# A change to a kernel

A Trainium2 kernel in Tile. Each change is traced through the code before it is run; then its result is given, and at the end why.

## The inputs

From the reference program:

~~~python
D_MODEL = 1024
BATCH = 1
SEQ = 256
DEPTH = 1
SSD_INNER = D_MODEL
SSD_HEAD_DIM = 64
SSD_HEADS = SSD_INNER // SSD_HEAD_DIM
SSD_GROUPS = 4
SSD_STATE = 128
SSD_CHUNK = 128
SSD_CONV = 4
SSD_BC = SSD_GROUPS * SSD_STATE
SSD_CONV_CH = SSD_INNER + 2 * SSD_BC
DT_MIN = 0.001
DT_MAX = 0.1
ATT_HEAD_DIM = 64
ATT_HEADS = D_MODEL // 128
ATT_INNER = ATT_HEADS * ATT_HEAD_DIM
Q_BLOCK = 128
N_GROUPS = 4
EXPERTS_PER_GROUP = 4
N_EXPERTS = N_GROUPS * EXPERTS_PER_GROUP
TOP_K = 2
EXPERT_FF = D_MODEL // 2
IN_SIZES = (SSD_INNER, SSD_CONV_CH, SSD_HEADS, ATT_INNER, ATT_INNER, ATT_INNER, ATT_HEADS, D_MODEL, D_MODEL)
N_IN = sum(IN_SIZES)
N_MOD = 6
DEEPNORM_ALPHA = (2 * DEPTH) ** 0.25
DEEPNORM_BETA = (8 * DEPTH) ** -0.25
LN_EPS = 1e-5
DEPTH_2 = 2
HEAD_DIM = 64
ROPE_THETA = 10000.0
NORM_EPS = 1e-6
QUERY_BLOCK = 128
N_MEM = 256
SWA_HEADS = 8
SWA_KV_HEADS = 2
SWA_WINDOW = 128
NSA_HEADS = 8
NSA_KV_GROUPS = 2
NSA_CMP_BLOCK = 32
NSA_CMP_STRIDE = 16
NSA_SEL_BLOCK = 64
def setup_inputs(seed=0):
    out = dict(first_inputs(seed))
    for name, value in second_inputs(seed + 1).items():
        if name != "x":
            out[name + "_2"] = value
    return out
def setup_inputs(seed=0):
    import zlib
    import numpy as np
    out = dict(_drawn_inputs(seed))
    spreads = {}
    factors = {'b_mod': 3.553,
     'conv_b': 5.441,
     'd_skip': 3.688,
     'ssd_norm_w': 4.55,
     'b_router_group': 6.046,
     'b_router_expert': 8.0,
     'swa_sinks_2': 3.651,
     'nsa_pe_k_2': 8.0,
     'mla_q_norm_2': 3.851,
     'norm_xattn_2': 3.464}
    for name, (base, spread) in spreads.items():
        noise = np.random.default_rng([zlib.crc32(name.encode()), seed]).standard_normal(out[name].shape)
        drawn = base * np.exp(spread * noise) if base else spread * noise
        out[name] = jnp.asarray(drawn.astype(out[name].dtype))
    for name, factor in factors.items():
        out[name] = (out[name] * factor).astype(out[name].dtype)
    return out
~~~

## The kernel

This version passes the check below. Parts that the changes do not touch are left out, as marked.

~~~python
from contextlib import ExitStack, contextmanager
import numpy as np
import concourse.bass as bass
import concourse.tile as tile
from concourse import mybir
F32 = mybir.dt.float32
F32R = mybir.dt.float32r
BF = mybir.dt.bfloat16
I32 = mybir.dt.int32
AF = mybir.ActivationFunctionType
ALU = mybir.AluOpType
AX = mybir.AxisListType
PSUM = bass.MemoryType.PSUM
P = 128
T = 256
D = 1024
NEG = -1e30
ALPHA = 2.0 ** 0.25
LN_EPS = 1e-5
RMS_EPS = 1e-6
FF = 2816
CST = {}
_parts = []
def _add(name, arr):
# ... lines 25 to 27 left out
    _parts.append(arr)
# ... lines 29 to 50 left out
    return u.to_broadcast(shape)
class Build:
    PAGES = {4: 21, 2: 7, 1: 5}
    RAW, HL = 6, 4
    def __init__(self, nc, tc, A, out, dbg=None, stop=None):
# ... lines 56 to 62 stand in the diff
        self.keep = []
    def a(self, kb, name, dt=F32):
        page = self.free[kb].pop(0)
        t = self.pool.tile([P, kb * 256], dt, tag=f"p{kb}_{page}", bufs=1, name=name)
        self.where[id(t)] = (kb, page)
        self.keep.append(t)
        return t
    def f(self, *tiles):
        for t in tiles:
            kb, page = self.where.pop(id(t))
            self.free[kb].append(page)
    def small(self, shape, name, bufs=2):
# ... lines 75 to 79 left out
        elif len(shape) == 4:
            v = v.rearrange("p (a b c) -> p a b c", a=shape[1], b=shape[2])
        return v
    PS = {"lin": 2, "S": 2, "tp": 1, "o": 1, "m": 2}
    def bank(self, tag, name):
        return self.ps.tile([P, 512], F32, tag=tag, bufs=self.PS[tag], name=name)
# ... lines 86 to 88 left out
    def raw(self, src, a, b):
        t = self.wp.tile([P, 2048], F32, tag="raw", bufs=self.RAW, name="raw")
        v = t[:, :a * b]
        self.lastraw = self.nc.sync.dma_start(v.rearrange("p (a b) -> p a b", a=a), src)
        return v
    def wparts(self, rv, b, pages=None):
        if self.behind:
            b0, self.behind = self.behind[0], self.behind[1:]
            with self.after(*b0):
                return self.wparts1(rv, b, pages)
        return self.wparts1(rv, b, pages)
    def wparts1(self, rv, b, pages):
        n = rv.shape[1]
        if pages is not None:
            hi, lo = self.a(4, "pwh", F32R), self.a(4, "pwl", F32R)
            pages += [hi, lo]
            hi, lo = hi[:, :n], lo[:, :n]
            self.nc.scalar.copy(hi, rv)
            self.weng.tensor_sub(lo, rv, hi.bitcast(F32))
# ... lines 108 to 115 stand in the diff
        s = max(1, 1024 // b) * b
        parts = []
        for i in range(0, a * b, s):
            parts += self.wparts(r[:, i:min(i + s, a * b)], b, pages)
        return parts
    def wpages(self, src, a, b):
        r, hi, lo = self.a(4, "pw"), self.a(4, "pwh", F32R), self.a(4, "pwl", F32R)
        self.nc.sync.dma_start(r.rearrange("p (a b) -> p a b", a=a), src)
        self.split(hi, lo, r)
        self.f(r)
        return [(hi[:, j:j + b], lo[:, j:j + b]) for j in range(0, 1024, b)], (hi, lo)
    def mm3(self, out, l, r, start, stop):
        m = self.nc.tensor.matmul
# ... lines 129 to 141 stand in the diff
        if inturn:
            todo.sort(key=lambda j: j[:2])
        for t, k, w in todo:
            self.mm3(ps[t][:, :n], [v[:, t * P:(t + 1) * P] for v in x(k)], w, k == 0, k == KT - 1)
        return ps
    def linS(self, x, KT, W, n0, b):
        ps = [self.bank("lin", f"psA{t}") for t in range(2)]
        used = []
        if isinstance(b, tuple):
            w = [self.wblk(W[:, o:o + 256].rearrange("(k p) n -> p k n", p=P), KT, 256, pages=used) for o in b]
            parts = lambda k: [(j * 256, w[j][k]) for j in range(2)]
            width = 256
        else:
            w = []
            for k0 in range(0, KT, 4):
                kk = min(4, KT - k0)
                w += self.wblk(W[k0 * P:(k0 + kk) * P, n0:n0 + b].rearrange("(k p) n -> p k n", p=P), kk, b, pages=used)
            parts = lambda k: [(0, w[k])]
            width = b
        def step(t, ks):
            n = len(parts(0))
            for j in range(n):
                for k in ks:
# ... lines 165 to 168 left out
                    m(out, xs[0], p[0], start=k == 0 and j == 0, stop=False, skip_group_check=n > 1)
                    m(out, xs[0], p[1], start=False, stop=False, skip_group_check=n > 1)
                    m(out, xs[1], p[0], start=False, stop=k == KT - 1, skip_group_check=n > 1)
        return ps, step, used
    def wB(self, KT, W, n0, r=None):
        return self.wblk(W[:, n0:n0 + 256].rearrange("(k p) n -> p k n", p=P), KT, 256, r)
    def linB(self, x, KT, W, n0, r=None, w=None):
        ps = self.bank("lin", "psB").rearrange("p (a b) -> p a b", a=2)
        w = w or self.wB(KT, W, n0, r)
        for f in range(2):
            for k in range(KT):
                self.mm3(ps[:, f, :], [v[:, f * P:(f + 1) * P] for v in w[k]], x(k), k == 0, k == KT - 1)
        return ps
    def split(self, hi, lo, src):
        return self.nc.scalar.copy(hi, src), self.nc.vector.tensor_sub(lo, src, hi.bitcast(F32))
    def newT(self, KT, name):
        n = (KT + 3) // 4
# ... lines 186 to 189 left out
    def T(self, xT):
        return lambda k: [v.rearrange("p (a b) -> p a b", a=4)[:, k % 4, :] for v in xT[k // 4]]
    def featT(self, src, KT, xT, t):
        s = slice(t * P, (t + 1) * P)
        for i in range(0, KT, 4):
            n = min(4, KT - i)
# ... lines 196 to 199 left out
            self.chain.append(self.split(h, l, pt))
    def rsq(self, src, mul, eps, n, name):
        v = self.small([P, n], name + "v")
        self.nc.gpsimd.tensor_scalar(v, src, float(mul), float(eps), op0=ALU.mult, op1=ALU.add)
# ... lines 204 to 212 left out
    def square(self, sq, n, x, out=None):
        c = slice(n * 512, (n + 1) * 512)
        self.nc.scalar.activation(sq[0][:, c] if out is None else out, x[:, c], AF.Square, accum_out=sq[1][:, n:n + 1])
        if n == 0:
            self.nc.gpsimd.tensor_scalar(sq[2], sq[1][:, 0:1], 1.0 / D, RMS_EPS, op0=ALU.mult, op1=ALU.add)
    def newsq(self):
        return [(self.a(4, "xn"), self.small([P, 2], "ssq"), self.small([P, 1], "sse")) for t in range(2)]
    def rms1(self, sq, r):
        nc = self.nc
        v = self.small([P, 1], "rv")
        nc.gpsimd.tensor_scalar(v, sq[1][:, 1:2], 1.0 / D, sq[2], op0=ALU.mult, op1=ALU.add)
# ... lines 224 to 245 left out
        self.f(g)
        return xT
    def lnstat(self, st, n, x):
        self.laststat = self.nc.vector.bn_stats(st[:, n, :], x[:, n * 512:(n + 1) * 512])
    def newst(self):
# ... lines 251 to 257 stand in the diff
        if st is None:
            st = self.small([P, 2, 6], "bst", 4)
            for n in range(2):
# ... lines 261 to 270 stand in the diff
            then(n)
    def bcast(self, kb, src, name, eng=None):
        n = src.shape[0]
        t = self.a(kb, name)
        (eng or self.nc.gpsimd).dma_start(t[:, :n], src.unsqueeze(0).to_broadcast([P, n]))
        return t
    def smax(self, S, nh, nk, nsink=None, gate=None):
# ... lines 278 to 285 left out
        for h in range(nh):
            le = nc.scalar.activation(pr[:, h, :], S[:, h, :], AF.Exp, bias=nm[:, h:h + 1], accum_out=den[:, h:h + 1])
# ... lines 288 to 298 left out
    def ptile(self, pr, nh, n, eng):
        nc = self.nc
        tp = self.bank("tp", "tp")[:, :nh * n * P].rearrange("p (a b) -> p a b", a=nh)
        for h in range(nh):
            for k in range(n):
                nc.tensor.transpose(tp[:, h, k * P:(k + 1) * P], pr[:, h, k * P:(k + 1) * P], self.ident)
        page = self.a(2, "PT")
        PT = page[:, :nh * n * P].rearrange("p (a b) -> p a b", a=nh)
        if eng == "s":
            nc.scalar.copy(PT, tp)
        else:
            nc.vector.tensor_copy(PT, tp)
        return page, PT
    def attn(self, qk, V, out, first=True, nsink=None, gate=None, swa=False):
# ... lines 313 to 315 left out
        for i, heads in ((0, (0, 1, 2, 3)), (1, (0, 1)), (1, (2, 3))):
            nk = (i + 1) * P
            nh = len(heads)
            S = self.bank("S", "S")[:, :nh * nk].rearrange("p (a b) -> p a b", a=nh)
            qk(S, heads, i, nk)
            if swa and i == 1:
                nc.tensor.matmul(S[:, :, 0:P], self.identb, self.smaskb.rearrange("p (a b) -> p a b", a=2), start=False, stop=False,
                                 skip_group_check=True)
            nc.tensor.matmul(S[:, :, i * P:nk], self.identb, mk(self.cmaskb, nh), start=False, stop=True, skip_group_check=True)
# ... lines 325 to 329 left out
        for h in range(4):
            q = o[(h % 2) * 64:(h % 2) * 64 + 64, h // 2, :]
            P0, P1 = PTs[0, 0][1], PTs[1, h // 2 * 2][1]
            nc.tensor.matmul(q[:, 0:P], V(h, 0), P0[:, h, :], start=first and h < 2, stop=True, skip_group_check=True)
            nc.tensor.matmul(q[:, P:T], V(h, 0), P1[:, h % 2, 0:P], start=False, stop=False, skip_group_check=True)
            nc.tensor.matmul(q[:, P:T], V(h, 1), P1[:, h % 2, P:T], start=False, stop=True, skip_group_check=True)
        for page, _ in PTs.values():
            self.f(page)
        return o
    def qkpairs(self, qT, kbd):
        def qk(S, heads, i, nk):
            for n, p in enumerate(sorted({h // 2 for h in heads})):
                self.nc.tensor.matmul(S[:, 2 * n:2 * n + 2, :], qT(p)[:, i * P:(i + 1) * P], kbd(p)[:, :, 0:nk],
                                      start=n == 0, stop=False, skip_group_check=True)
# ... lines 344 to 346 left out
    def osplit(self, oT, g, o):
        h, l = [v.rearrange("p (a b) -> p a b", a=4)[:, 2 * g:2 * g + 2, :] for v in oT[0]]
        self.split(h, l, o)
    def run(self):
        nc, tc, A = self.nc, self.tc, self.A
        with tc.tile_pool(name="cst", bufs=1) as self.cp, tc.tile_pool(name="w", bufs=2) as self.wp, \
                tc.tile_pool(name="sm", bufs=2) as self.sm, tc.tile_pool(name="pages", bufs=1) as self.pool, \
                tc.tile_pool(name="ps", bufs=1, space=PSUM) as self.ps:
            self.setup()
            self.kx, self.vx = {}, {}
            mT = self.memT(0)
            self.keys(0, mT)
            self.freeT(mT)
# ... lines 360 to 378 left out
    def setup(self):
        nc, A, cp = self.nc, self.A, self.cp
# ... lines 381 to 385 left out
        pt = self.bank("m", "ptc0")
# ... lines 387 to 391 left out
        self.modq = cp.tile([P, 2, 8], F32, name="modq")
# ... lines 393 to 398 left out
        nc, A, cp = self.nc, self.A, self.cp
# ... lines 400 to 406 left out
        pt = self.bank("m", "pt0")
# ... lines 408 to 420 left out
        nc, A, cp = self.nc, self.A, self.cp
# ... lines 422 to 454 left out
        self.late = mp, rr, r1, rd, d8
# ... lines 456 to 468 left out
        pt = self.bank("m", "pt1")
# ... lines 470 to 475 left out
    def after(self, *ins):
        with ExitStack() as e:
            for i in ins:
                e.enter_context(self.tc.issue_after(i.ins))
            yield
    def ropetables(self):
        nc, A, cp, C = self.nc, self.A, self.cp, self.C
# ... lines 483 to 503 left out
        nc.scalar.activation(cs, r, AF.Sin, scale=0.5)
# ... lines 505 to 514 left out
    def modps(self, j, n, acc, late=False):
        ps = self.bank("m", "psmod")
# ... lines 517 to 541 left out
    def mod01(self, j, n):
        acc = self.a(4, "macc")
# ... lines 544 to 555 left out
    def modsteps(self, j):
        acc = self.a(4, "macc")
# ... lines 558 to 567 left out
    def modendq(self, ja):
        j, acc = ja
        ps = self.bank("m", "psmod")
# ... lines 571 to 579 left out
    def modend(self, ja):
        j, acc = ja
# ... lines 582 to 584 left out
    def mod_tm(self, j, dst):
        for n in range(2):
            ps = self.bank("m", "pmod")
            for k in range(4):
                kt = n * 4 + k
                self.nc.tensor.matmul(ps[:, k * P:(k + 1) * P], self.modf[:, j, kt:kt + 1].to_broadcast([P, P]), self.ident,
                                      start=True, stop=True, skip_group_check=True)
            self.nc.scalar.copy(dst[:, n * 512:(n + 1) * 512], ps)
    def modtp(self, xn, i, tag="m"):
        pt = self.bank(tag, "ptr").rearrange("p (k n) -> p k n", k=4)
# ... lines 595 to 598 left out
        pt = self.bank("m", "ptr").rearrange("p (k n) -> p k n", k=4)
# ... lines 600 to 602 left out
    def modT(self, pt, hf, i, js, dve=True):
        for k in range(4):
            kt = i * 4 + k
# ... lines 606 to 610 left out
    def mixer1(self):
        nc, A = self.nc, self.A
        W = A["w_in"][0]
        v4 = lambda t: t.rearrange("p (a b) -> p a b", a=4)
        hT = self.newT(8, "hT")
        xn = [self.a(4, f"xn{t}") for t in range(2)]
# ... lines 617 to 625 left out
        def half(i, eng):
            for t in range(2):
                page = self.a(2, "hf")
                hf = v4(page)
                self.modT(pts[t, i], hf, i, 0, i == 1)
                h, l = [v4(v)[:, :, t * P:(t + 1) * P] for v in hT[i]]
                nc.scalar.copy(h, hf)
                eng.tensor_sub(l, hf, h.bitcast(F32))
                self.f(page)
# ... lines 635 to 666 left out
        nc.scalar.activation(e, az, AF.Exp, scale=-1.0)
# ... lines 668 to 724 left out
        ps = self.linA(x, 8, W, 4112, 512)
# ... lines 726 to 779 left out
        for g in range(4):
# ... lines 781 to 790 left out
            for j in range(2):
                ab = self.bank("S", "ab").rearrange("p (r n) -> p r n", r=2)
                for r in range(2):
                    h = g * 4 + 2 * j + r
                    nc.tensor.matmul(ab[:, r, :], self.ident[:16, h:h + 1].to_broadcast([16, P]), cumT, start=r == 0, stop=False,
                                     skip_group_check=True)
                eAp = self.a(1, "eA")
                eA = eAp.rearrange("p (r l) -> p r l", r=2)
                nc.scalar.activation(eA, ab[:, :, P:T], AF.Exp)
                nc.tensor.matmul(ab, self.identb, self.dmaskb, start=False, stop=True, skip_group_check=True)
# ... lines 801 to 806 left out
                nc.vector.tensor_mul(eA, eA, bc(Cf[:, g, P:T], 1, 2))
                for r in range(2):
                    h = g * 4 + 2 * j + r
                    o = y[r * 64:r * 64 + 64, j, :]
                    nc.tensor.matmul(o[:, 0:P], xdt[0][:, h, :], seg[:, r, 0, :], start=True, stop=True, skip_group_check=True)
                    nc.tensor.matmul(o[:, P:T], xdt[1][:, h, :], seg[:, r, 1, :], start=True, stop=False, skip_group_check=True)
                    nc.tensor.matmul(o[:, P:T], prev[:, 2 * j + r, :], eA[:, r, :], start=False, stop=True, skip_group_check=True)
                self.f(eAp, sgp)
                k = g * 2 + j
                nc.vector.scalar_tensor_tensor(G(k), xbc(k), self.dsk[:, k:k + 1], y[:, j, :], op0=ALU.mult, op1=ALU.add)
# ... lines 817 to 819 left out
        for b in range(4):
            ps = self.linB(x, 8, W, b * 256)
            zlast = nc.scalar.activation(v4(zp[b // 2])[:, 2 * (b % 2):2 * (b % 2) + 2, :], ps, AF.Silu)
        sg = [[self.a(4, f"sg{j}{t}") for t in range(2)] for j in range(2)]
        with self.after(zlast):
            self.ropetables()
        steps = self.modsteps(5)
        def step5():
            nonlocal mod5
            with self.after(self.lastraw):
                mod5 = next(steps)
        mod5 = None
        for j in (1, 0):
            for n in range(2):
                ps = self.linA(x, 8, W, 4632 + j * D + n * 512, 512)
                step5()
                for t in range(2):
                    nc.scalar.activation(sg[j][t][:, n * 512:(n + 1) * 512], ps[t], AF.Sigmoid)
# ... lines 838 to 845 left out
        nc.vector.tensor_reduce(gs, v4(sq[0]).rearrange("p k t -> p t k"), axis=AX.X, op=ALU.add)
        gs1 = self.a(1, "gs1")
        nc.vector.tensor_reduce(gs1, v4(sq[1]).rearrange("p k t -> p t k"), axis=AX.X, op=ALU.add)
        pg = self.bank("m", "pg")
        for t in range(2):
            for n, q in enumerate((gs, gs1)):
                nc.tensor.matmul(pg[:, t:t + 1], q[:, t * P:(t + 1) * P], self.ones[:, 0:1], start=n == 0, stop=n == 1)
        gss = self.small([P, 2], "gss", 1)
        nc.vector.tensor_copy(gss, pg[:, 0:2])
        grs = self.rsq(gss, 1.0 / D, LN_EPS, 2, "grs")
        gT = self.newT(8, "gT")
        for j in range(2):
            for k in range(4):
                nc.vector.tensor_scalar(v4(Gp[j])[:, k, :], v4(Gp[j])[:, k, :], self.ssdw[:, 4 * j + k:4 * j + k + 1], None, op0=ALU.mult)
            self.split(gT[j][0], gT[j][1], Gp[j])
        self.f(*xp, gs, gs1)
        for n in range(2):
            c = slice(n * 512, (n + 1) * 512)
            ps = self.linA(self.T(oT), 4, A["w_att_o"][0], n * 512, 512)
            step5()
            for t in range(2):
                nc.vector.tensor_mul(sg[1][t][:, c], sg[1][t][:, c], ps[t])
        self.freeT(oT)
        for n in range(2):
            c = slice(n * 512, (n + 1) * 512)
            ps = self.linA(self.T(gT), 8, A["w_ssd_o"][0], n * 512, 512, inturn=n == 1)
            step5()
            for t in range(2):
                v = sg[0][t][:, c]
                nc.vector.scalar_tensor_tensor(v, ps[t], grs[:, t:t + 1], v, op0=ALU.mult, op1=ALU.mult)
                nc.vector.tensor_add(sg[1][t][:, c], sg[1][t][:, c], v)
        self.freeT(gT)
        mT = self.newT(8, "mT")
        for t in range(2):
            self.featT(sg[1][t], 8, mT, t)
        c = self.chain[-4:]
        self.behind = [(), (), c[1], c[1]] + [c[3]] * 4
        with self.after(*self.chain[-1]):
            self.mT0 = self.memT(0)
        gt = self.a(4, "gt1")
        self.mod_tm(2, gt)
        g = self.bcast(4, A["ln1_g"][0], "l1g")
        b = self.bcast(4, A["ln1_b"][0], "l1b")
        st = self.newst()
        for n in range(2):
            c = slice(n * 512, (n + 1) * 512)
            ps = self.linA(self.T(mT), 8, A["w_o"][0], n * 512, 512, inturn=True)
            for t in range(2):
                nc.vector.tensor_mul(sg[0][t][:, c], ps[t], gt[:, c])
                nc.vector.scalar_tensor_tensor(sg[0][t][:, c], self.x[t][:, c], ALPHA, sg[0][t][:, c], op0=ALU.mult, op1=ALU.add)
# ... lines 896 to 907 stand in the diff
        o = self.small([P, 2, 4], name, 1)
        nc.vector.tensor_tensor(o, x, bc(mx, 2, 4), op=ALU.is_ge)
        nc.vector.tensor_mul(o, o, bc(self.C("prio"), 1, 2))
        m = self.small([P, 2], name + "m", 1)
        nc.vector.tensor_reduce(m, o, axis=AX.X, op=ALU.max)
        nc.vector.tensor_tensor(o, o, bc(m, 2, 4), op=ALU.is_equal)
        return o
    def rmax(self, x, name, op=ALU.max):
# ... lines 916 to 922 stand in the diff
        self.nchunk += 1
        if kind == "r":
            r = self.raw(src, n, b)
            return [r[:, k * b:(k + 1) * b] for k in range(n)]
        out = []
        for h, tag in enumerate(("hi", "lo")):
            m = n // 2
            t = self.wp.tile([P, 1024], F32, tag=tag, bufs=self.HL, name="wx")
            v = t.rearrange("p (a b) -> p a b", a=m)
            self.lastraw = self.nc.sync.dma_start(v, src[:, h * m:(h + 1) * m, :])
            out += [v[:, k, :] for k in range(m)]
        return out
    def moe(self):
        nc, tc, A = self.nc, self.tc, self.A
# ... lines 937 to 941 left out
        hT = [self.a(4, f"h2T{i}") for i in range(2)]
        xh = [self.a(4, f"xnh{t}", F32R) for t in range(2)]
        xl = [self.a(4, f"xnl{t}", F32R) for t in range(2)]
        pl = self.bank("o", "plog")
# ... lines 946 to 952 stand in the diff
                for k in range(4):
                    kt = i * 4 + k
                    o = v4(hT[i])[:, k, ts]
# ... lines 956 to 968 stand in the diff
        nc.vector.tensor_add(lg, pl[:, 0:40].rearrange("p (a b) -> p a b", a=2), bc(self.rb, 1, 2))
        gl = lg[:, :, 0:4]
        gm = self.rmax(gl, "gm")
        oh = self.first(gl, gm, "oh")
# ... lines 973 to 975 left out
        nc.vector.tensor_reduce(ein, pr.rearrange("p t g e -> p t e g"), axis=AX.X, op=ALU.add)
# ... lines 977 to 979 left out
        nc.vector.scalar_tensor_tensor(e2, o1, NEG, ein, op0=ALU.mult, op1=ALU.add)
# ... lines 981 to 988 left out
        for t in range(2):
            nc.tensor.matmul(pk[:, t * 16:t * 16 + 16], self.stri, sf[:, t, :], start=True, stop=t == 0, skip_group_check=True)
        nc.tensor.matmul(pk[:, 16:32], self.ones, sf[:, 0, :], start=False, stop=True, skip_group_check=True)
        rr = self.small([P, 2, 16], "rr", 1)
        nc.vector.scalar_tensor_tensor(rr, pk[:, 0:32].rearrange("p (a b) -> p a b", a=2), 1.0, sf, op0=ALU.add, op1=ALU.mult)
        nc.vector.tensor_scalar(rr, rr, -1.0, None, op0=ALU.add)
# ... lines 995 to 1000 left out
        gp = self.rmax(ex, "gp", ALU.add)
# ... lines 1002 to 1006 left out
        nc.vector.tensor_scalar(w1, d, 1.0, None, op0=ALU.add)
# ... lines 1008 to 1017 left out
        gov = self.small([P, 2, 16], "gov", 1)
        nc.vector.scalar_tensor_tensor(gov, rr, 63.5, g16, op0=ALU.is_ge, op1=ALU.mult)
        ov = self.small([P, 2, 16], "ov", 1)
        nc.vector.tensor_scalar(ov, rr, 63.5, None, op0=ALU.is_ge)
        of = self.small([P, 1], "of", 1)
        nc.vector.tensor_reduce(of, ov.rearrange("p t e -> p (t e)"), axis=AX.X, op=ALU.add)
        pf = self.bank("o", "pof")
        nc.tensor.matmul(pf[:, 0:1], self.ones, of, start=True, stop=True)
        oi = self.cp.tile([1, 1], I32, name="oi")
# ... lines 1027 to 1035 stand in the diff
        def gather(b, k):
            ps = self.bank("o" if k % 2 else "tp", "pga")
            for t in range(2):
                r = Sp[t][:, b * 512:(b + 1) * 512]
                for n, v in enumerate((xh, xl)):
# ... lines 1041 to 1051 stand in the diff
        Sf = [v.bitcast(F32) for v in Sp]
        def slots(q):
            pg = self.bank("m", "pgs")
            pt = v4(self.bank("m", "pst"))
            for j in range(2):
                e = slice(2 * (q + 4 * j), 2 * (q + 4 * j) + 2)
                for t in range(2):
                    sq = Sf[t][:, (q + 4 * j) * P:(q + 4 * j + 1) * P]
                    nc.tensor.matmul(pg[:, 2 * j:2 * j + 2], sq, g16[:, t, e], start=t == 0, stop=t == 1, skip_group_check=True)
                    nc.tensor.transpose(pt[:, 2 * j + t, :], sq, self.ident)
            for i in range(2):
                c = slice(i * 64, (i + 1) * 64)
                nc.vector.tensor_copy(gs[c, :].rearrange("p (j q) -> p q j", j=2)[:, q, :], pg[c, 0:4].rearrange("p (j i) -> p i j", i=2)[:, i, :])
# ... lines 1065 to 1088 stand in the diff
                yh, yl, yp = self.a(2, "yh", F32R), self.a(2, "yl", F32R), self.a(2, "yf")
                nc.vector.tensor_mul(yp, y[n], gt[:, n * 512:(n + 1) * 512])
                self.split(yh, yl, yp)
# ... lines 1092 to 1126 stand in the diff
                for k in range(2):
                    for n in range(2):
                        for i in range(2):
                            nc.tensor.matmul(y[n][i * 64:i * 64 + 64, :], v4(hx)[:, 2 * c + k, i * 64:i * 64 + 64], w[i][k][:, n * 512:(n + 1) * 512],
                                             start=c == 0 and k == 0, stop=c == 1 and k == 1, skip_group_check=True)
            self.f(hid, hx)
            late = y
        with self.after(self.lastraw):
            mT = self.memT(1)
            w = self.wB(8, A["w_xkv_2"][1], 0)
        self.combine(ST[1][:, 3, :], evac(late), acc, st)
        self.f(*xgp[1], *STp)
        with self.after(self.lastraw):
            g = self.bcast(4, A["ln2_g"][0], "l2g", nc.sync)
            b = self.bcast(4, A["ln2_b"][0], "l2b", nc.sync)
        self.keys(1, mT, w)
        def filler():
            self.values(1, mT)
            self.freeT(mT)
        self.filler = filler
        self.sq = self.newsq()
        for t in range(2):
# ... lines 1149 to 1158 stand in the diff
                xn = self.a(4, "xov")
                self.ln(xn, self.x[t])
                for i in range(2):
                    pt = self.modtq(xn, i)
                    for k in range(4):
                        kt = i * 4 + k
                        nc.vector.tensor_scalar(v4(hT[i])[:, k, t * P:(t + 1) * P], pt[:, k, :], self.modq[:, 1, kt:kt + 1], self.modq[:, 0, kt:kt + 1],
                                                op0=ALU.mult, op1=ALU.add)
                self.f(xn)
            for e in range(16):
                hid = [self.a(2, f"hov{t}") for t in range(2)]
                for j, n in enumerate(("w_gate", "w_up")):
                    ps = [self.bank("lin", f"pov{t}") for t in range(2)]
                    for k0 in range(0, 8, 2):
                        w = self.a(4, "wov")
                        wv = w.rearrange("p (a b) -> p a b", a=2)
                        nc.sync.dma_start(wv, A[n][0, e].rearrange("(p k) n -> p k n", k=8)[:, k0:k0 + 2, :])
                        for k in range(k0, k0 + 2):
                            for t in range(2):
                                nc.tensor.matmul(ps[t], v4(hT[k // 4])[:, k % 4, t * P:(t + 1) * P], wv[:, k - k0, :], start=k == 0, stop=k == 7)
                        self.f(w)
                    for t in range(2):
                        if j == 0:
                            nc.scalar.activation(hid[t], ps[t], AF.Silu)
                        else:
                            nc.vector.scalar_tensor_tensor(hid[t], hid[t], gov[:, t, e:e + 1], ps[t], op0=ALU.mult, op1=ALU.mult)
                for t in range(2):
                    pt = v4(self.bank("m", "ptov"))
                    for k in range(4):
                        nc.tensor.transpose(pt[:, k, :], hid[t].rearrange("p (f k) -> p k f", k=4)[:, k, :], self.ident)
                    nc.scalar.copy(v4(hid[t]), pt)
                for n in range(2):
                    c = slice(n * 512, (n + 1) * 512)
                    ps = [self.bank("lin", f"pod{t}") for t in range(2)]
                    for k0 in range(0, 4, 2):
                        w = self.a(4, "wov")
                        wv = w.rearrange("p (a b) -> p a b", a=2)
                        nc.sync.dma_start(wv, A["w_down"][0, e].rearrange("(p j) n -> p j n", j=4)[:, k0:k0 + 2, c])
                        for k in range(k0, k0 + 2):
                            for t in range(2):
                                nc.tensor.matmul(ps[t], v4(hid[t])[:, k, :], wv[:, k - k0, :], start=k == 0, stop=k == 3)
                        self.f(w)
                    for t in range(2):
                        tmp = self.a(2, "tov")
                        nc.vector.tensor_mul(tmp, ps[t], self.gt2[:, c])
                        nc.vector.tensor_add(acc[t][:, c], acc[t][:, c], tmp)
# ... lines 1205 to 1207 left out
    def combine(self, ST, y, acc, st=None):
        nc = self.nc
        for n in range(2):
            c = slice(n * 512, (n + 1) * 512)
            for t in range(2):
                ps = self.bank("o" if t else "tp", "pco")
                nc.tensor.matmul(ps, ST[:, t * P:(t + 1) * P], y[n][0], start=True, stop=False)
                nc.tensor.matmul(ps, ST[:, t * P:(t + 1) * P], y[n][1], start=False, stop=True)
                nc.vector.tensor_add(acc[t][:, c], acc[t][:, c], ps)
                if st is not None:
                    self.lnstat(st[t], n, acc[t])
        self.f(*y[0], *y[1])
    def glu(self, pg, pu):
        h = self.a(2, "hid")
        hv = h.rearrange("p (a b) -> p a b", a=2)
        self.nc.scalar.activation(hv, pg, AF.Silu)
        self.nc.vector.tensor_mul(hv, hv, pu)
        hl = self.a(4, "hhl", F32R)
        self.split(hl[:, 0:512], hl[:, 512:1024], h)
# ... lines 1227 to 1247 left out
    def tp4(self, src, dst, t, scale=1.0):
        pt = self.bank("m", "tp4").rearrange("p (a b) -> p a b", a=4)
        for k in range(4):
            self.nc.tensor.transpose(pt[:, k, :], src[:, k * P:(k + 1) * P], self.ident)
        self.nc.scalar.activation(dst.rearrange("p (a b) -> p a b", a=4)[:, :, t * P:(t + 1) * P], pt, AF.Copy, scale=scale)
    def kdiag(self, src, dst, t):
        nc = self.nc
        s = slice(t * P, (t + 1) * P)
        pt = self.bank("m", "tpk")[:, :T].rearrange("p (a b) -> p a b", a=2)
# ... lines 1257 to 1259 left out
        nc.scalar.copy(d[0:64, :, 0, s], pt[0:64])
        nc.scalar.copy(d[64:P, :, 1, s], pt[64:P])
# ... lines 1262 to 1272 left out
    def mixer2(self, l):
        nc, A = self.nc, self.A
        W = A["w_in_2"][l]
# ... lines 1276 to 1278 left out
        x = self.T(hT)
# ... lines 1280 to 1284 left out
        self.behind = [(), (), self.chain[1], self.chain[1]] + [self.chain[3]] * 4
        ps = self.linA(x, 8, W, 2072, 384, inturn=True)
# ... lines 1287 to 1293 left out
        ps = self.linA(x, 8, W, 2456, 288, tag="S")
# ... lines 1295 to 1302 left out
        ps = self.linA(x, 8, W, 0, 512)
# ... lines 1304 to 1351 left out
        ps = self.linA(x, 8, W, 512, 256)
# ... lines 1353 to 1366 left out
        ps = self.linA(x, 8, W, 1280, 512)
# ... lines 1368 to 1375 left out
        ps = self.linA(x, 8, W, 768, 512)
# ... lines 1377 to 1385 left out
        ps = self.linA(x, 8, W, 1792, 280)
# ... lines 1387 to 1396 left out
        for g in range(2):
            o = None
            for kD, vv, j in ((ksD, vsp, 1), (kwD, vwp, 2)):
                def out(o=o, g=g):
# ... lines 1401 to 1403 left out
                    for p in range(2):
                        h = g * 4 + 2 * p
                        nc.tensor.matmul(o[:, p, :], vbd[:, h:h + 2, :].rearrange("p a b -> p (a b)"), pcT, start=p == 0, stop=False,
                                         skip_group_check=True)
# ... lines 1408 to 1414 left out
        sg = {}
# ... lines 1416 to 1431 left out
        mT = self.newT(8, "mT")
# ... lines 1433 to 1435 left out
        for j in range(3):
            self.f(*sg[j])
# ... lines 1438 to 1440 left out
        self.behind = [(), (), c[1], c[1]] + [c[3]] * 4
        for n in range(2):
            c = slice(n * 512, (n + 1) * 512)
            ps = self.linA(self.T(mT), 8, A["w_out_2"][l], n * 512, 512, inturn=True)
            for t in range(2):
                nc.vector.scalar_tensor_tensor(self.x[t][:, c], ps[t], 0.5, self.x[t][:, c], op0=ALU.mult, op1=ALU.add)
                self.square(self.sq[t], n, self.x[t])
        self.freeT(mT)
        for t in range(2):
            self.dump(f"xa{l}", self.x[t], t)
    def compress(self, l, kcv, bqT, gat):
        nc, A = self.nc, self.A
# ... lines 1453 to 1479 left out
        nc.scalar.activation(th, cm, AF.Tanh, scale=0.5)
        nc.vector.tensor_scalar(sT, cm, 0.5, None, op0=ALU.mult)
        nc.vector.scalar_tensor_tensor(sT, th, 1.0, sT, op0=ALU.add, op1=ALU.mult)
# ... lines 1483 to 1496 left out
        sc = self.bank("m", "scmp")[:, 0:T].rearrange("p (t h c) -> p t h c", t=2, h=8)
        for t in range(2):
            for p in range(4):
                nc.tensor.matmul(sc[:, t, 2 * p:2 * p + 2, :], bqT.rearrange("p (a b) -> p a b", a=4)[:, p, t * P:(t + 1) * P],
                                 kbd[:, p // 2, :, :], start=True, stop=True, skip_group_check=True)
# ... lines 1502 to 1510 left out
        nc.vector.tensor_reduce(den, E, axis=AX.X, op=ALU.add)
        nc.vector.scalar_tensor_tensor(den, den, 0.0, den, op0=ALU.is_equal, op1=ALU.add)
# ... lines 1513 to 1516 left out
        pt = self.bank("m", "ptc")
        for t in range(2):
            nc.tensor.transpose(pt[:, t * P:(t + 1) * P], E[:, t, :, :].rearrange("p h c -> p (h c)"), self.ident)
        nc.scalar.copy(pcT, pt[:, 0:T])
        self.f(Ep)
        return pcT, vbdp
    def memT(self, l):
# ... lines 1524 to 1526 left out
        if self.memr is None:
            self.memr = []
            for t in range(2):
# ... lines 1530 to 1532 left out
                    self.f(junk)
                self.memr.append(self.rms1(sq[t], self.cp.tile([P, 1], F32, name=f"memr{t}")))
        return self.normT([q[0] for q in sq], self.A["norm_mem_2"][l], "memT", sq, self.nc.scalar if not self.kx else None, self.memr)
    def keys(self, l, mT, w=None):
        self.kx[l] = self.a(4, "kT")
# ... lines 1538 to 1546 stand in the diff
        self.nc.scalar.activation(self.small([P, 1], "prime"), self.ones[:, 0:1], func)
    def xattn(self, l):
        nc, A = self.nc, self.A
        v4 = lambda t: t.rearrange("p (a b) -> p a b", a=4)
# ... lines 1551 to 1553 left out
        self.behind = [self.mend, self.mend, self.chain[1], self.chain[1]]
        ps, step, used = self.linS(self.T(hT), 8, A["w_xq_2"][l], 0, 512)
        oT = self.newT(4, "oxT")
        def query(t):
            q = self.a(2, "xq")
            nc.scalar.copy(q, ps[t])
            self.tp4(q, qT, t, 128.0 ** -0.5)
            self.f(q)
        def probs(t):
            r = []
            for b in range(2):
                S = self.bank("S", "S").rearrange("p (a b) -> p a b", a=2)
                for n in range(2):
                    nc.tensor.matmul(S[:, n, :], v4(qT)[:, 2 * b + n, t * P:(t + 1) * P], v4(kT)[:, 2 * b + n, :], start=True, stop=True)
                r.append(self.smax(S, 2, T))
            return r
        def mix(t, r):
            o = self.bank("o", "oT").rearrange("p (a b) -> p a b", a=4)
            for b, (page, pr) in enumerate(r):
                PT = self.ptile(pr, 2, 2, "s" if b and t else "v")
                self.f(page)
                for n in range(2):
                    h = 2 * b + n
                    for kb in range(2):
                        nc.tensor.matmul(o[:, h, :], vx[:, kb * 512 + h * P:kb * 512 + (h + 1) * P],
                                         PT[1][:, n, kb * P:(kb + 1) * P], start=kb == 0, stop=kb == 1, skip_group_check=True)
                self.f(PT[0])
            h, l = [v.rearrange("p (a b) -> p a b", a=4)[:, :, t * P:(t + 1) * P] for v in oT[0]]
            self.split(h, l, o)
# ... lines 1583 to 1586 left out
        behind = self.chain[3]
# ... lines 1588 to 1594 left out
        self.behind = [behind] * 4
        w = [self.wblk(A["w_xo_2"][l][:, n * 512:(n + 1) * 512].rearrange("(k p) n -> p k n", p=P), 4, 512) for n in range(2)]
        for t in range(2):
            mix(t, (p0, p1)[t])
            for n in range(2):
                c = slice(n * 512, (n + 1) * 512)
                ps = self.bank("lin", f"psA{t}")
                for k in range(4):
                    self.mm3(ps, [v[:, t * P:(t + 1) * P] for v in self.T(oT)(k)], w[n][k], k == 0, k == 3)
# ... lines 1604 to 1609 left out
    def ffn(self, l):
        nc, A = self.nc, self.A
        W = A["w_gate_up_2"][l]
        hT = self.normT(self.x, A["norm_ffn_2"][l], "hT", self.sq)
        x = self.T(hT)
        self.behind = [self.pend, self.pend, self.chain[1], self.chain[1]]
        self.weng = nc.vector
        ps, step, used = self.linS(x, 8, W, 0, (0, FF))
        self.weng = nc.vector
        self.behind = [self.chain[3]] * 4
        hl = self.a(4, "hhl", F32R)
        hid = [hl]
        for t in range(2):
# ... lines 1623 to 1626 left out
            pt = self.bank("m", "pth")[:, 0:T].rearrange("p (a b) -> p a b", a=2)
# ... lines 1628 to 1630 left out
            self.split(hv[:, 0], hv[:, 1], pt)
            self.f(h)
        self.f(*used)
        for b in range(1, 11):
            pg = self.linB(x, 8, W, b * 256)
            pu = self.linB(x, 8, W, FF + b * 256)
            hid.append(self.glu(pg, pu))
        self.freeT(hT)
        acc = [[self.bank("S", f"pd0{n}") for n in range(2)], [self.bank(q, f"pd1{n}") for n, q in enumerate(("tp", "o"))]]
        todo = []
        for b in range(11):
            w = self.wblk(A["w_down_2"][l][b * 256:(b + 1) * 256, :].rearrange("(k p) n -> p k n", p=P), 2, D)
# ... lines 1643 to 1664 left out
    arrays, A = {}, {}
# ... lines 1666 to 1675 left out
~~~

## The check

Each version is built for the chip and then run in the instruction-level simulator with its race detector on. The run must end, and the outputs must be finite and agree with the reference within bounds. A version can fail by a data race, a semaphore race, a deadlock, NaN or inf, wrong values, a read of memory that it has not written, or a refusal by the build. The simulator fills memory that was never written with NaN and refuses most reads of bytes that still belong to an earlier tile. Tile gives a tile its slot at its first write; tiles of one tag take their slots in the order in which the code first writes them, while other ready work may be reordered; a deadlock over slots is found when the kernel is built.

## Change 1, to the kernel above

~~~diff
--- before.py
+++ after.py
@@ -56,7 +56,6 @@
         self.nc, self.tc, self.A, self.out, self.dbg, self.stop = nc, tc, A, out, dbg or {}, stop
         self.wsplits = []
         self.weng = nc.vector
-        self.loeng = []
         self.pre, self.chain, self.behind, self.memr = {}, [], [], None
         self.free = {kb: list(range(n)) for kb, n in self.PAGES.items()}
         self.where = {}
@@ -108,8 +107,7 @@
             return [(hi[:, j:j + b], lo[:, j:j + b]) for j in range(0, n, b)]
         hi = self.wp.tile([P, 1024], F32R, tag="hi", bufs=self.HL, name="whi")[:, :n]
         lo = self.wp.tile([P, 1024], F32R, tag="lo", bufs=self.HL, name="wlo")[:, :n]
-        self.wsplits.append((self.nc.scalar.copy(hi, rv), self.loeng.pop(0).tensor_sub(lo, rv, hi.bitcast(F32)) if self.loeng else
-                             self.nc.vector.tensor_sub(lo, rv, hi.bitcast(F32))))
+        self.wsplits.append(self.split(hi, lo, rv))
         return [(hi[:, j:j + b], lo[:, j:j + b]) for j in range(0, n, b)]
     def wblk(self, src, a, b, r=None, pages=None):
         r = self.raw(src, a, b) if r is None else r
@@ -129,13 +127,13 @@
         m(out, l[0], r[0], start=start, stop=False)
         m(out, l[0], r[1], start=False, stop=False)
         self.lastmm = m(out, l[1], r[0], start=False, stop=stop)
-    def linA(self, x, KT, W, n0, n, r=None, inturn=False, tag="lin"):
+    def linA(self, x, KT, W, n0, n, r=None, inturn=False, tag="lin", ws=None):
         ps = [self.bank(tag, f"psA{t}") for t in range(2)]
         kb = min(KT, 4)
         todo = []
         for k0 in range(0, KT, kb):
             kk = min(kb, KT - k0)
-            w = self.wblk(W[k0 * P:(k0 + kk) * P, n0:n0 + n].rearrange("(k p) n -> p k n", p=P), kk, n, r)
+            w = ws[k0:k0 + kk] if ws else self.wblk(W[k0 * P:(k0 + kk) * P, n0:n0 + n].rearrange("(k p) n -> p k n", p=P), kk, n, r)
             for t in range(2):
                 for k in range(kk):
                     todo.append((t, k0 + k, w[k]))
@@ -251,7 +249,7 @@
         return [self.small([P, 2, 6], "bst", 4) for t in range(2)]
     def lnfin(self, st):
         mv = self.small([P, 2], "bmv", 4)
-        self.nc.vector.bn_aggr(mv, st)
+        self.lastaggr = self.nc.vector.bn_aggr(mv, st)
         return mv, self.rsq(mv[:, 1:2], 1.0, LN_EPS, 1, "rs")
     def ln(self, out, x, st=None):
         nc = self.nc
@@ -261,10 +259,13 @@
                 self.lnstat(st, n, x)
         mv, r = self.lnfin(st)
         nc.vector.tensor_scalar(out, x, mv[:, 0:1], r, op0=ALU.subtract, op1=ALU.mult)
-    def lngb(self, out, v, st, g, b, then):
+    def lngb(self, out, v, st, g, b, then, mid=None):
         nc = self.nc
         mv, r = self.lnfin(st)
-        nc.vector.scalar_tensor_tensor(v, v, mv[:, 0:1], g, op0=ALU.subtract, op1=ALU.mult)
+        i = nc.vector.scalar_tensor_tensor(v, v, mv[:, 0:1], g, op0=ALU.subtract, op1=ALU.mult)
+        if mid:
+            with self.after(i):
+                mid()
         for n in range(2):
             c = slice(n * 512, (n + 1) * 512)
             nc.vector.scalar_tensor_tensor(out[:, c], v[:, c], r, b[:, c], op0=ALU.mult, op1=ALU.add)
@@ -896,12 +897,14 @@
                 self.lnstat(st[t], n, sg[0][t])
         self.freeT(mT)
         self.modend(mod5)
-        self.behind0 = [(), (self.laststat,)]
+        rv = [self.raw(A["w_xkv_2"][0][k * 512:(k + 1) * 512, 512:].rearrange("(k p) n -> p k n", p=P), 4, 512) for k in range(2)]
+        self.wv0 = self.wparts(rv[0][:, :1024], 512)
+        self.v0part = lambda i: self.wv0.extend(self.wparts(rv[i // 2][:, i % 2 * 1024:(i % 2 + 1) * 1024], 512))
         self.st2 = self.newst()
         for t in range(2):
-            self.lngb(self.x[t], sg[0][t], st[t], g, b, lambda n, t=t: self.lnstat(self.st2[t], n, self.x[t]))
+            self.lngb(self.x[t], sg[0][t], st[t], g, b, lambda n, t=t: self.lnstat(self.st2[t], n, self.x[t]),
+                      (lambda: self.v0part(1)) if t else None)
             self.dump("x1", self.x[t], t)
-        self.behind0 += [(self.laststat,)] * 2
         self.f(g, b, gt, *sg[0], *sg[1])
     def first(self, x, mx, name):
         nc = self.nc
@@ -916,7 +919,7 @@
         m = self.small([P, 2], name, 1)
         self.nc.vector.tensor_reduce(m, x, axis=AX.X, op=op)
         return m
-    CHUNKS = "rrhrh"
+    CHUNKS = "rrrrrrhhhh"
     def wchunk(self, src):
         n, b = src.shape[1:]
         kind = self.CHUNKS[self.nchunk % len(self.CHUNKS)]
@@ -946,7 +949,14 @@
         xns = []
         for t in range(2):
             xn = self.a(4, "xn")
-            self.ln(xn, self.x[t], self.st2[t])
+            mv, r = self.lnfin(self.st2[t])
+            if t:
+                with self.after(self.lastaggr):
+                    self.v0part(2)
+            i = nc.vector.tensor_scalar(xn, self.x[t], mv[:, 0:1], r, op0=ALU.subtract, op1=ALU.mult)
+            if t:
+                with self.after(i):
+                    self.v0part(3)
             ts = slice(t * P, (t + 1) * P)
             for i in range(2):
                 pt = self.modtq(xn, i)
@@ -956,13 +966,14 @@
                     if k % 2:
                         nc.vector.tensor_scalar(o, pt[:, k, :], self.modq[:, 1, kt:kt + 1], self.modq[:, 0, kt:kt + 1], op0=ALU.mult, op1=ALU.add)
                     else:
-                        nc.scalar.activation(o, pt[:, k, :], AF.Identity, scale=self.modq[:, 1, kt:kt + 1], bias=self.modq[:, 0, kt:kt + 1])
+                        lastev = nc.scalar.activation(o, pt[:, k, :], AF.Identity, scale=self.modq[:, 1, kt:kt + 1], bias=self.modq[:, 0, kt:kt + 1])
             for k in range(8):
                 nc.tensor.matmul(pl[:, t * 20:t * 20 + 20], v4(hT[k // 4])[:, k % 4, ts], wr[:, k, :], start=k == 0, stop=k == 7)
             xns.append(xn)
         self.f(wrp)
         for t, xn in enumerate(xns):
-            nc.scalar.copy(xh[t], xn)
+            with self.after(lastev):
+                nc.scalar.copy(xh[t], xn)
             nc.gpsimd.tensor_sub(xl[t], xn, xh[t].bitcast(F32))
             self.f(xn)
         lg = self.small([P, 2, 20], "lg", 1)
@@ -1027,9 +1038,7 @@
         nc.vector.tensor_scalar(of[0:1], pf[0:1, 0:1], 1.0, None, op0=ALU.min)
         nc.vector.tensor_copy(oi, of[0:1])
         self.f(*hT)
-        self.behind = self.behind0
-        self.loeng = [nc.vector, nc.vector, nc.gpsimd, nc.gpsimd]
-        self.values(0, self.mT0)
+        self.values(0, self.mT0, self.wv0)
         self.freeT(self.mT0)
         xg = [[self.a(4, f"xg{b}{i}").rearrange("p (a b) -> p a b", a=2) for i in range(4)] for b in range(2)]
         xgp = [self.keep[-8:-4], self.keep[-4:]]
@@ -1041,11 +1050,11 @@
                     nc.tensor.matmul(ps, v[t].rearrange("p (q k) -> p k q", k=8)[:, k, :], r, start=t == 0 and n == 0, stop=t == 1 and n == 1)
             o = xg[b][k // 2][:, k % 2, :]
             if k % 2:
-                nc.vector.tensor_scalar(o, ps, self.modq[:, 1, k:k + 1], self.modq[:, 0, k:k + 1], op0=ALU.mult, op1=ALU.add)
+                return nc.vector.tensor_scalar(o, ps, self.modq[:, 1, k:k + 1], self.modq[:, 0, k:k + 1], op0=ALU.mult, op1=ALU.add)
             else:
                 nc.scalar.activation(o, ps, AF.Identity, scale=self.modq[:, 1, k:k + 1], bias=self.modq[:, 0, k:k + 1])
         for k in range(8):
-            gather(0, k)
+            lastgather = gather(0, k)
         gs = self.small([P, 8], "gs", 1)
         STp = [self.a(4, f"ST{i}", F32R) for i in range(2)]
         ST = [v4(v) for v in STp]
@@ -1065,24 +1074,22 @@
             for j in range(2):
                 nc.scalar.copy(ST[j][:, q, :].rearrange("p (a b) -> p a b", a=2), pt[:, 2 * j:2 * j + 2, :])
         acc = [self.a(4, f"acc{t}") for t in range(2)]
-        for t in range(2):
-            nc.gpsimd.tensor_scalar(acc[t], self.x[t], ALPHA, 1.0, op0=ALU.mult, op1=ALU.mult)
+        with self.after(lastgather):
+            for t in range(2):
+                nc.vector.tensor_scalar(acc[t], self.x[t], ALPHA, None, op0=ALU.mult)
         gt = self.gt2 = self.a(4, "gt2")
         st = self.newst()
         self.nchunk = 0
         W = [A[n][0] for n in ("w_gate", "w_up", "w_down")]
         wgu = lambda j, e, c: W[j][e].rearrange("(p k) n -> p k n", k=8)[:, 4 * c:4 * c + 4, :]
         wdn = lambda e, c: W[2][e].rearrange("(p j) n -> p j n", j=4)[:, 2 * c:2 * c + 2, :]
-        def half(q, j):
-            ps = self.bank("lin", "pgu")
-            for c in range(2):
-                w = ready.pop(0) if ready else [self.wchunk(wgu(j, 2 * q + i, c)) for i in range(2)]
-                for k in range(4):
-                    kt = 4 * c + k
-                    for i in range(2):
-                        x = xg[q // 4][kt // 2][:, kt % 2, q % 4 * P + i * 64:q % 4 * P + i * 64 + 64]
-                        self.lastmm = nc.tensor.matmul(ps[i * 64:i * 64 + 64, :], x, w[i][k], start=kt == 0, stop=kt == 7, skip_group_check=True)
-            return ps
+        def half(q, j, c, ps):
+            w = [self.wchunk(wgu(j, 2 * q + i, c)) for i in range(2)]
+            for k in range(4):
+                kt = 4 * c + k
+                for i in range(2):
+                    x = xg[q // 4][kt // 2][:, kt % 2, q % 4 * P + i * 64:q % 4 * P + i * 64 + 64]
+                    nc.tensor.matmul(ps[i * 64:i * 64 + 64, :], x, w[i][k], start=kt == 0, stop=kt == 7, skip_group_check=True)
         def evac(y):
             r = []
             for n in range(2):
@@ -1092,35 +1099,44 @@
                 self.f(yp)
                 r.append((yh, yl))
             return r
-        late, ready = None, []
+        late = None
+        pg = self.bank("lin", "pg")
+        for c in range(2):
+            half(0, 0, c, pg)
+        slots(0)
         for q in range(8):
             if q == 4:
                 self.f(*Sp, *xh, *xl, *xgp[0])
-                ready += [[self.wchunk(wgu(0, 8 + i, c)) for i in range(2)] for c in range(2)]
-                self.overflow(oi, gov, acc)
-            pg = half(q, 0)
-            if q == 0:
-                slots(0)
-                self.mod_tm(5, gt)
-            elif q < 4:
-                gather(1, 2 * q - 2)
-            pu = half(q, 1)
-            if late:
-                self.combine(ST[(q - 1) // 4][:, (q - 1) % 4, :], evac(late), acc)
+            if q == 5:
+                self.overflow(flag, gov, acc)
+            pu = self.bank("lin", "pu")
+            for c in range(2):
+                half(q, 1, c, pu)
             hid = self.a(2, "hid")
             nc.scalar.activation(hid, pg, AF.Silu)
             nc.vector.scalar_tensor_tensor(hid, hid, gs[:, q:q + 1], pu, op0=ALU.mult, op1=ALU.mult)
-            if q < 3:
-                gather(1, 2 * q + 1)
-                slots(q + 1)
-            elif q == 3:
-                gather(1, 6)
-                gather(1, 7)
+            if q == 0:
+                self.mod_tm(5, gt)
+            if q == 1:
+                flag = nc.values_load(oi[0:1, 0:1], min_val=0, max_val=1)
+            if q < 4:
+                gather(1, 2 * q)
+            if late:
+                self.combine(ST[(q - 1) // 4][:, (q - 1) % 4, :], evac(late), acc)
+            if q < 7:
+                pg = self.bank("lin", "pg")
+                half(q + 1, 0, 0, pg)
             pt = v4(self.bank("m", "pth"))
             for k in range(4):
                 nc.tensor.transpose(pt[:, k, :], hid.rearrange("p (f k) -> p k f", k=4)[:, k, :], self.ident)
             hx = self.a(2, "hx")
             nc.scalar.copy(v4(hx), pt)
+            if q < 4:
+                gather(1, 2 * q + 1)
+            if q < 3:
+                slots(q + 1)
+            if q < 7:
+                half(q + 1, 0, 1, pg)
             y = [self.bank("S", f"yg{n}") for n in range(2)]
             for c in range(2):
                 w = [self.wchunk(wdn(2 * q + i, c)) for i in range(2)]
@@ -1149,10 +1165,9 @@
             self.lngb(self.x[t], acc[t], st[t], g, b, lambda n, t=t: self.square(self.sq[t], n, self.x[t]))
             self.dump("x2", self.x[t], t)
         self.f(g, b, gt, *acc)
-    def overflow(self, oi, gov, acc):
+    def overflow(self, flag, gov, acc):
         nc, A = self.nc, self.A
         v4 = lambda t: t.rearrange("p (a b) -> p a b", a=4)
-        flag = nc.values_load(oi[0:1, 0:1], min_val=0, max_val=1)
         with self.tc.If(flag > 0):
             hT = [self.a(4, f"hovT{i}") for i in range(2)]
             for t in range(2):
@@ -1538,9 +1553,9 @@
         for b in range(2):
             ps = self.linB(self.T(mT), 8, self.A["w_xkv_2"][l], b * 256, w=None if b else w)
             self.nc.scalar.copy(self.kx[l][:, b * 512:(b + 1) * 512].rearrange("p (a b) -> p a b", a=2), ps)
-    def values(self, l, mT):
+    def values(self, l, mT, w=None):
         self.vx[l] = self.a(4, "vx")
-        ps = self.linA(self.T(mT), 8, self.A["w_xkv_2"][l], 512, 512)
+        ps = self.linA(self.T(mT), 8, self.A["w_xkv_2"][l], 512, 512, ws=w)
         for t in range(2):
             self.nc.scalar.copy(self.vx[l][:, t * 512:(t + 1) * 512], ps[t])
     def prime(self, func):
~~~

### Trace

1. The diff, hunk by hunk.
- `__init__`: `loeng` goes.
- `wparts1`: the `wsplits` entry becomes `self.split(hi, lo, rv)` (tags `hi`, `lo`).
- `linA` gains `ws`; `lnfin` keeps `lastaggr`; `lngb` gains `mid`.
- `mixer1`: two `raw` tiles `rv`, split parts 0 and 1, and `behind0` removed.
- `CHUNKS` becomes "rrrrrrhhhh".
- `moe` head: `ln` inlined, parts 2 and 3 split, `xh` copies after `lastev`.
- `values` takes `wv0`; `gather` returns its odd instruction; `acc` moves from gpsimd to vector.
- `half` takes `c` and `ps`; the q loop is software-pipelined (banks `lin`, `m`, `tp`, `o`, `S`).
- `overflow` moves to q == 5 and takes `flag`.

2. `wparts1`. `split` issues `nc.scalar.copy(hi, src)` and `nc.vector.tensor_sub(lo, src, hi.bitcast(F32))`, the same pair as the former default. Only gpsimd's two subtracts move to vector, and the operands are SBUF.

3. Do the prepared weights match what `linA` would have loaded? `rv[k]` is rows 512k to 512k+511 and columns 512 to 1023, as [P, 4, 512], which is the source `linA` formed for k0 = 4k. `wparts(rv[0][:, :1024], 512)` gives entries k = 0, 1. `v0part(1)` takes `rv[0][:, 1024:2048]`, part 2 `rv[1][:, 0:1024]`, part 3 the rest. They are called once each in the order 1 (`lngb`, t = 1), 2, 3 (`moe`, t = 1), so `wv0` has 8 entries in K order, and `ws[k0:k0 + kk]` picks 0..3 and 4..7.

4. Stale `behind` entries would put wrong edges on these splits. The list set before `w_o` has 2 + 2 + 4 = 8 entries. Each `w_o` `linA` calls `wblk` twice, each with s = 1024 over 2048 columns, thus 4 `wparts` per call and 8 over n = 0, 1. The list is empty when `rv` is split.

5. Could the held `hi`/`lo` slots lock? HL = 4, and four parts hold all four slots of each tag until `values(0, ...)` reads them. Printed code between them calls no other `wparts` or `wchunk`; lines 937 to 941 are unseen. The first `h` chunk comes seventh, after `values` in code order, and `values` depends only on `rv` and `mT0`. `raw`: two of six slots held, freed by the four splits. No circle is visible.

6. The ordering edges. `after(i)` adds edges only on the named engine. `v0part(1)` puts its vector subtract behind `lngb`'s first `scalar_tensor_tensor`; parts 2 and 3 sit behind `lastaggr` and the normalising op. `lastev` is bound at even k, last at t = 1, i = 1, k = 2; both `xh` copies are on scalar and come later. Each edge runs from earlier to later code, so no cycle. `i` is then reused by `for i in range(2)` after its last use as an instruction.

7. `lastgather = gather(0, k)` ends with k = 7, odd, so it holds the vector instruction and not None. `acc` is `x * ALPHA` on vector with a None second scalar, a form the code uses elsewhere. Value unchanged.

8. Run the q loop. Before it, pg(0) is filled with c = 0, 1 and `slots(0)` writes gs columns 0 and 4. q = 0: pu, hid, `mod_tm(5, gt)`, gather(1,0), pg(1) c = 0, gather(1,1), slots(1), pg(1) c = 1. q = 3: gather(1,6), pg(4) c = 0, gather(1,7), pg(4) c = 1. Does pg(4) read `xg[1]` too soon? c = 0 reads kt 0..3, gathered at q = 0 and 1; c = 1 reads kt 4..7, and kt 7 is written just before. `gs[:, 3]` comes from slots(3) at q = 2. `gt` is written at q = 0, before `evac` at q = 1. At q = 4 `xgp[0]` is freed after its last reader, half(3, 1). At q = 7 no new pg is made.

9. pg(q+1) stays open between c = 0 and c = 1, while other matmuls write `m` and `o` banks. The Trainium skill's PSUM page confines `first_mm` clearing to one bank and the written quadrants, and the two i halves are partitions 0..63 and 64..127. The sum is safe.

10. `lin` has two banks: pg(0) and pu(0); pg(1) takes pg(0)'s after Silu, pu(1) takes pu(0)'s after the multiply. `S`: y(q) follows `combine(evac(late))`, so two banks suffice.

11. At q = 5 `overflow` runs with pg(5) already filled and unread, since its Silu comes after the If. Overflow asks for `pov0` and `pov1`, both `lin`. With pg(5) that is three tiles for two slots. Is this a deadlock? Silu(5) cannot help once the block has started, as the If is a discrete unit. Inside it, `pov0` k = 0 takes the one free slot and the first write of `pov1` must wait. The `pov0` matmuls k = 1..7 do not depend on `pov1`; they need four `wov` pages at once, because each is also held for `pov1`. Visible page holders then are kx, vx, xg[1] (4), ST (2), acc (2), gt: 11 of 21, leaving 10, and `hovT` takes 2. Eight pages in rotation cover four loads. So `pov0` can finish, its Silu frees the bank, and `pov1` follows in the required first-write order. j = 1 and `pod` (two pages) serialise likewise; the multiply on `pov0` at j = 1 needs only `hov0`. This rests on ready work being reordered past a blocked first write, including within the If. It remains the main risk.

12. 2 KiB pages: `hid` is now held during `evac`. Peak is hid 1 + n = 0's pair 2 + n = 1's three = 6, against 7. Any 2 KiB page held from unseen lines would count as well; one more fits.

13. `flag` is bound at q = 1 from `oi`, which vector wrote before the loop, and it is used at q = 5. The call is the same `values_load` with bounds 0 and 1. `of` and `oi` have no later writer in printed code.

14. `wchunk`: the `r` form gives n slices of one raw tile, the `h` form n/2 from each of `hi` and `lo`; both give the full list for n = 4 and n = 2. The pattern of 10 only changes which buffer holds a chunk, and each pair is used at once. The removed `ready` list has no remaining reader in printed code, nor have `behind0` and `loeng`.

15. Weighing. Data, order of first writes and page counts agree. The riskiest access is `pov1` against live pg(5); it is closed by `nc.scalar.activation(hid[t], ps[t], AF.Silu)`, which frees `pov0` independently of `pov1`. If the scheduler would not step past that write, the build would find a deadlock. The forecast is a pass, with deadlock as the chief alternative.

Verdict before the run: it passes the check (chance of passing: 70 in 100).

### Result

The version deadlocked.

~~~text
DeadlockException: Deadlock detected!
Tile kbd_12825 (needed by I-12826, InstMemset from kernel.py::1505) is waiting for a slot of tag 's_kbd_64' of pool 'sm' (bufs=1); all of that tag's slots are held by kbd_8081.
Tile pov0_4275 (needed by I-4212, BassTileConditionalBlock from kernel.py::1171) is waiting for a slot of tag 'lin' of pool 'ps' (bufs=2); only 1 of that tag's slots is held (by pg_4146), but this control-flow block can't start until as many are free as its body uses.
Tile raw_6143 (needed by I-6144, InstDMACopy from kernel.py::91) is waiting for a slot of tag 'raw' (without tag= or offset=, a tile's tag is its name) of pool 'w' (bufs=6); all of that tag's slots are held by raw_6034, raw_6036, raw_6117, raw_6119, raw_6131, raw_6133.
Tile wx_6156 (needed by I-6157, InstDMACopy from kernel.py::935) is waiting for a slot of tag 'hi' of pool 'w' (bufs=4); all of that tag's slots are held by wx_6046, wx_6050, wx_6094, wx_6098.
Tile wx_6158 (needed by I-6159, InstDMACopy from kernel.py::935) is waiting for a slot of tag 'lo' of pool 'w' (bufs=4); all of that tag's slots are held by wx_6048, wx_6052, wx_6096, wx_6100.
If the tiles on a line above must be live at the same time, raise bufs= for their tag or give some of them another tag.
  line 1687, in kernel: with tile.TileContext(nc) as tc:
~~~

## Trying a fix

Step 11 counts three `lin` tiles for two slots, but lets the block start on one free slot. The message refuses that: pov0_4275's block I-4212 needs as many `lin` slots free as its body uses, and `pov0` with `pov1` makes two, while pg_4146 holds one. The change fills pg(5) at q == 4 and then calls `overflow` at q == 5 before Silu(5), the reader that would release pg(5). The kbd, raw and wx lines are most likely work queued behind the block. A repair can open the block where no `lin` bank is live. Between the multiply that reads pu(5) and the allocation of pg(6) both are spent, and the pipelined loop stays whole.

~~~diff
--- before.py
+++ after.py
@@ -1108,6 +1108,4 @@
             if q == 4:
                 self.f(*Sp, *xh, *xl, *xgp[0])
-            if q == 5:
-                self.overflow(flag, gov, acc)
             pu = self.bank("lin", "pu")
             for c in range(2):
@@ -1120,4 +1118,6 @@
             if q == 1:
                 flag = nc.values_load(oi[0:1, 0:1], min_val=0, max_val=1)
+            if q == 5:
+                self.overflow(flag, gov, acc)
             if q < 4:
                 gather(1, 2 * q)
~~~

Silu(5) and the multiply precede the block and need nothing from it, so both `lin` slots come free before `pov0`. The two `S` banks of `late` stay live, but the body takes only `lin` and, as far as printed, `m`. The new load is `hid` on one 2 KiB page beside `hov0`, `hov1` and `tov`: four of seven. The 4 KiB count is unchanged. A fault hidden behind the deadlock, in the later page or slot order, is the remaining risk. Chance of passing: 84 in 100.

The patched version passed the check.

The run confirms that the block fits where the patched version opens it, after the multiply and before pg(6); it was not run on a chip. The patch cures the deadlock and keeps the pipelined loop. It gives up the early call: the block now stands behind the whole of pu(5). Only the block was moved and the `kbd`, `raw` and `wx` waits no longer deadlock, which bears out that they followed from the blocked block. The page count held too: `self.free[kb].pop(0)` would have raised an error on an empty list.

## Why change 1 failed

The deciding rule is in the message: an `If` block starts only when every slot its body uses for new tiles is free. Tile schedules everything inside as a discrete unit, so no reader within the body can help to open it. In the earlier kernel `self.overflow(oi, gov, acc)` stood before `pg = half(q, 0)`, when every gate and up bank already had its reader ahead of the block.

On a chip. The build stops while the instructions are being ordered, so no program exists and nothing reaches a chip.

The trace in hindsight. Step 11 assumed that `pov0` may start inside the block in the one free bank, and that its own Silu would free that bank for `pov1`. Slots are not handed out that way: the whole body's need must be free before the block starts. The step had itself written "the If is a discrete unit" without applying that to slots; its chain of pages and Silus inside the block was beside the point.

Step 15 repeated that false closure; it named the right outcome as its chief alternative, but for another reason, a blocked write inside the body. Step 10 counted `lin` without the block. The patched version opens the block where that count holds even with the body's two banks added.

To carry over. When tiles stay live across a `tc.If` whose body does not use them, as an open PSUM tile of a software-pipelined loop does, add those of each tag to all the slots of that tag that the body uses; the sum must fit `bufs`, because the block starts only when the slots for its new tiles are free.
